# A change to a kernel

A Trainium2 kernel in raw Bass. Each change is traced through the code before it is run; then its result is given, and at the end why.

## The inputs

From the reference program:

~~~python
D_MODEL = 1024
BATCH = 1
SEQ = 1024
DEPTH = 1
DEC_BATCH = 1
DEC_SEQ = 512
PAST_LEN = 128
RWKV_HEAD = 64
RWKV_WIDTH = D_MODEL // 2
RWKV_HEADS = RWKV_WIDTH // RWKV_HEAD
DECAY_LORA = 64
ICLR_LORA = 64
GATE_LORA = 128
GN_EPS = 64e-5
MLA_HEADS = 8
QK_NOPE = 64
QK_ROPE = 32
V_HEAD = 64
Q_LORA = 768
KV_LORA = 256
ROPE_THETA = 10000.0
Q_BLOCK = 128
N_GROUPS = 4
EXPERTS_PER_GROUP = 8
N_EXPERTS = N_GROUPS * EXPERTS_PER_GROUP
TOP_K = 2
D_EXPERT = 256
MOE_BLOCK = 128
N_BRANCHES = 2
EPS = 1e-6
RWKV_COLS = 3 * RWKV_WIDTH + 2 * DECAY_LORA + 2 * ICLR_LORA + GATE_LORA
MLA_COLS = Q_LORA + KV_LORA + QK_ROPE
GATE_COLS = N_BRANCHES * D_MODEL
IN_COLS = RWKV_COLS + MLA_COLS + GATE_COLS
RWKV_SPLITS = (RWKV_WIDTH, 2 * RWKV_WIDTH, 3 * RWKV_WIDTH,
               3 * RWKV_WIDTH + DECAY_LORA, 3 * RWKV_WIDTH + 2 * DECAY_LORA,
               3 * RWKV_WIDTH + 2 * DECAY_LORA + ICLR_LORA,
               3 * RWKV_WIDTH + 2 * DECAY_LORA + 2 * ICLR_LORA)
~~~

The reference program's inputs, by name, type and shape:

~~~text
x_prompt: float32 [1, 1024, 1024]
x_sample: float32 [1, 512, 1024]
c_prompt: float32 [1, 1024]
c_sample: float32 [1, 1024]
w_ada: float32 [1, 1024, 6144]
b_ada: float32 [1, 6144]
norm1: float32 [1, 1024]
w_in: float32 [1, 1024, 5024]
shift_mu: float32 [1, 2, 1920]
decay_w0: float32 [1, 2, 512]
decay_up: float32 [1, 2, 64, 512]
iclr_a0: float32 [1, 2, 512]
iclr_up: float32 [1, 2, 64, 512]
gate_up: float32 [1, 128, 512]
k_k: float32 [1, 512]
k_a: float32 [1, 512]
r_k: float32 [1, 8, 64]
gn_w: float32 [1, 512]
gn_b: float32 [1, 512]
w_o_rwkv: float32 [1, 512, 1024]
q_a_norm: float32 [1, 768]
w_uq: float32 [1, 768, 768]
kv_a_norm: float32 [1, 256]
w_uk: float32 [1, 256, 512]
w_uv: float32 [1, 256, 512]
q_nope_norm: float32 [1, 64]
q_rope_norm: float32 [1, 32]
k_nope_norm: float32 [1, 64]
k_rope_norm: float32 [1, 32]
w_o_mla: float32 [1, 512, 1024]
b_merge: float32 [1, 2048]
w_out: float32 [1, 1024, 1024]
norm2: float32 [1, 1024]
w_rg: float32 [1, 1024, 4]
b_rg: float32 [1, 4]
w_re: float32 [1, 1024, 32]
b_re: float32 [1, 32]
w13: float32 [1, 32, 1024, 512]
w2: float32 [1, 32, 256, 1024]
~~~

## The kernel

This version passes the check below. Parts that the changes do not touch are left out, as marked.

~~~python
from contextlib import ExitStack
import numpy as np
import concourse.bass as bass
from concourse import mybir
ALU = mybir.AluOpType
ACT = mybir.ActivationFunctionType
AX = mybir.AxisListType
F32 = mybir.dt.float32
I32 = mybir.dt.int32
U32 = mybir.dt.uint32
F32R = mybir.dt.float32r
P = 128
D = 1024
DF = D // P
SEQS = (1024, 512)
TOK = sum(SEQS)
TT = TOK // P
NB = 512
NT = TOK // NB
EPS = 1e-6
COLS = {}
_n = 0
for _name, _w in (("norm1", 8), ("mu_prev", 24), ("mu_next", 24), ("b_merge", 16),
                  ("w0", 8), ("a0", 8), ("k_k", 4), ("k_a", 4), ("r_k", 4), ("gn_w", 4), ("gn_b", 4),
                  ("qa_norm", 6), ("kva_norm", 2), ("q_gain", 1), ("k_gain", 1)):
    COLS[_name] = (_n, _w)
    _n += _w
NCOLS = _n
SHIFT1, SCALE1, GATE1, SHIFT2, SCALE2, GATE2 = range(6)
N_SHIFTED = 24
N_GATES = 16
class Chain:
    def __init__(self, eng, sem, base=0, i=None, per=0):
        self.eng, self.sem, self.base, self.i, self.per, self.n = eng, sem, base, i, per, 0
    def value(self):
        v = self.base + self.n
        return v if self.i is None else self.i * self.per + v
    def __call__(self, ins):
        self.n += 1
        ins.then_inc(self.sem, 1)
        self.eng.wait_ge(self.sem, self.value())
    def end(self):
        assert self.i is None or self.n == self.per, (self.n, self.per)
def alone(eng, sem):
    eng.sem_inc(sem, 1)
class Scope:
    def __init__(self, nc, ctx):
        self.nc, self.ctx, self.sems = nc, ctx, []
        ctx.callback(self.clear)
    def clear(self):
        if self.sems:
            self.nc.clear_and_free_semaphores(self.sems)
            self.nc.all_engine_barrier()
    def sb(self, name, shape, dt=F32):
        return self.ctx.enter_context(self.nc.sbuf_tensor(name, shape, dt))
    def ps(self, name, shape, dt=F32):
        return self.ctx.enter_context(self.nc.psum_tensor(name, shape, dt))
    def sem(self, name):
        self.sems.append(self.nc.alloc_semaphore(name))
        return self.sems[-1]
def col(consts, name, k=0, n=None):
    first, width = COLS[name]
    return consts["cols"][:, first + k:first + (width if n is None else k + n)]
def split_product(nc, out, w, x, start, stop):
    nc.tensor.matmul(out, w[0], x[1], start=start, stop=False)
    nc.tensor.matmul(out, w[1], x[0], start=False, stop=False)
    return nc.tensor.matmul(out, w[0], x[0], start=False, stop=stop)
def keep_busy(nc, consts, out, n):
    for _ in range(n):
        nc.tensor.matmul(out, consts["ident"][:], consts["p_end"][:].rearrange("p d f n -> p (d f n)"), start=True, stop=True)
def load_constants(nc, dram, consts):
    with ExitStack() as ctx:
        s = Scope(nc, ctx)
        loaded = s.sem("constants_loaded")
        block = ctx.enter_context(nc.Block())
        @block.sync
        def _(sp):
            sp.dma_start(consts["cols"][:], dram["cols"][:, :]).then_inc(loaded, 16)
            sp.dma_start(consts["ident"][:], dram["ident"][:, :]).then_inc(loaded, 16)
            sp.dma_start(consts["ones"][:], dram["ones"][:, :]).then_inc(loaded, 16)
# ... lines 81 to 87 stand in the diff
        c_rows = s.sb("c_rows", [2 * DF, P])
        c_col = s.sb("c_col", [P, 2 * DF])
        c_tanh = s.sb("c_tanh", [P, 2 * DF])
        c_silu = s.sb("c_silu", [P, DF, GRP])
# ... lines 92 to 98 stand in the diff
        h = s.sb("h_tile32", [P, 2, DF, P])
        ps_c = s.ps("ps_c", [P, 512])
        ps_mod = s.ps("ps_mod", [P, 2, 512])
        ps_row = s.ps("ps_mod_row", [2, 512])
        ps_x = [s.ps(f"ps_x_turned{b}", [P, 2, 512]) for b in range(2)]
        names = ("c_in", "pick_in", "bias_in", "c_turned", "tanh", "cleared", "c_half", "silu", "parts_full", "parts_kept", "row_full", "rows", "rows_turned",
                 "mod", "scale1", "summed", "rms_in", "rms", "inverse", "normed", "turned", "h_dve", "h_act", "h_hi", "h_lo")
# ... lines 106 to 115 stand in the diff
        @block.sync
        def _(sp):
            def load_w(t):
                if t >= ADA:
                    sp.wait_ge(m["parts_full"], t - ADA + 1)
                sp.dma_start(w[:, t % ADA], dram["w_ada"][t]).then_inc(w_in[t % ADA], 16)
            sp.dma_start(c_rows[:], dram["c"][:, :]).then_inc(m["c_in"], 16)
# ... lines 123 to 129 stand in the diff
            for t in range(N):
                if t + ADA < N:
                    load_w(t + ADA)
                if t + ADA == N - 1:
# ... lines 134 to 140 stand in the diff
            for t in range(N):
                if t >= BUF:
                    pool.wait_ge(m["normed"], t - BUF + 1)
                pool.dma_start(x[:, t % BUF], dram["x"][P * t:P * t + P, :]).then_inc(x_in[t % BUF], 16)
            pool.wait_ge(first["loaded"][0], 16)
            nc.gpsimd.tensor_copy(first["high"][0][:], first["raw"][:, 0]).then_inc(first["hi_ready"][0], 1)
            pool.wait_ge(first["hi_ready"][0], 1)
            nc.gpsimd.tensor_tensor(first["low"][0][:], first["raw"][:, 0], first["high"][0][:].bitcast(F32), ALU.subtract).then_inc(first["split"][0], 1)
        @block.tensor
        def _(pe):
            pe.wait_ge(m["c_in"], 16)
            nc.tensor.transpose(ps_c[:, 0:2 * DF], c_rows[:], consts["ident"][0:2 * DF, 0:2 * DF]).then_inc(m["c_turned"], 1)
            def turn_rows(t):
                pe.wait_ge(m["normed"], t + 1)
                if t >= 2:
                    pe.wait_ge(m["h_dve"], t - 1)
                    pe.wait_ge(m["h_act"], t - 1)
                for f in range(DF):
                    mm = nc.tensor.transpose(ps_x[t % 2][:, f // HALF, P * (f % HALF):P * (f % HALF) + P], xn[:, t % 2, P * f:P * f + P], consts["ident"][:])
                mm.then_inc(m["turned"], 1)
            def partial(t):
                pe.wait_ge(w_in[t % ADA], 16 * (t // ADA) + 16)
                if t >= 2:
                    pe.wait_ge(m["parts_kept"], t - 1)
                for r in range(DF // 4):
                    for g in range(4):
                        mm = nc.tensor.matmul(ps_mod[GRP * g:GRP * g + GRP, t % 2], c_silu[:, 4 * r + g], w[:, t % ADA, 4 * r + g],
                                              start=(r == 0), stop=(r == DF // 4 - 1))
                mm.then_inc(m["parts_full"], 1)
            def sum_parts(t):
                pe.wait_ge(m["parts_kept"], t + 1)
                if t >= 1:
                    pe.wait_ge(m["rows"], t)
                nc.tensor.matmul(ps_row[:], pick[:], parts[:, t % 2], start=True, stop=True).then_inc(m["row_full"], 1)
            pe.wait_ge(m["silu"], 1)
            pe.wait_ge(m["pick_in"], 16)
            for t in range(NEED):
                partial(t)
                if t < 2:
                    turn_rows(t)
                sum_parts(t)
                pe.wait_ge(m["rows"], t + 1)
                for f in range(4):
                    at = 2 * (4 * t + f)
                    mm = nc.tensor.transpose(ps_c[:, 64 + at:64 + at + 2], rows[:, 512 * t + P * f:512 * t + P * f + P], consts["ident"][0:2, 0:2])
                mm.then_inc(m["rows_turned"], 1)
            for t in range(NEED, N):
                for i in beside[t]:
                    if i + 2 < N:
                        turn_rows(i + 2)
                partial(t)
                if t > NEED:
                    sum_parts(t - 1)
            sum_parts(N - 1)
        @block.scalar
        def _(act):
            act.wait_ge(m["c_turned"], 1)
            nc.scalar.activation(c_tanh[:], ps_c[:, 0:2 * DF], ACT.Tanh, scale=0.5).then_inc(m["tanh"], 1)
            def squares(t):
                act.wait_ge(x_in[t % BUF], 16 * (t // BUF) + 16)
                if t >= 2:
                    act.wait_ge(m["turned"], t - 1)
                nc.scalar.activation(xn[:, t % 2], x[:, t % BUF], ACT.Square, accum_out=ss[:, t % 2, 0:1]).then_inc(m["summed"], 1)
                act.wait_ge(m["rms_in"], t + 1)
                nc.scalar.activation(ss[:, t % 2, 1:2], ss[:, t % 2, 0:1], ACT.Sqrt).then_inc(m["rms"], 1)
            def modulate(t):
                q = int(t >= SEQS[0] // P)
                act.wait_ge(m["turned"], t + 1)
                if t >= 2:
                    act.wait_ge(m["h_lo"], t - 1)
                for f in range(HALF, DF):
                    ins = nc.scalar.activation(h[:, t % 2, f], ps_x[t % 2][:, 1, P * (f - HALF):P * (f - HALF) + P], ACT.Identity,
                                               bias=mod[:, SHIFT1, q, f:f + 1], scale=consts["scale1"][:, q, f:f + 1])
                ins.then_inc(m["h_act"], 1)
            def high(t):
                act.wait_ge(m["h_act"], t + 1)
                act.wait_ge(m["h_dve"], t + 1)
                nc.scalar.copy(h_hi[:, :, toks(t)], h[:, t % 2]).then_inc(m["h_hi"], 1)
            def keep_parts(t):
                act.wait_ge(m["parts_full"], t + 1)
                if t >= 2:
                    act.wait_ge(m["row_full"], t - 1)
                nc.scalar.copy(parts[:, t % 2], ps_mod[:, t % 2]).then_inc(m["parts_kept"], 1)
            squares(0)
            squares(1)
            for t in range(NEED):
                keep_parts(t)
                if t == 1:
                    squares(2)
            act.wait_ge(m["scale1"], 1)
            for t in range(NEED, N):
                for i in beside[t]:
                    modulate(i)
                    if i + 3 < N:
                        squares(i + 3)
                    high(i)
                if t > NEED:
                    keep_parts(t - 1)
            keep_parts(N - 1)
        @block.vector
        def _(dve):
            V = nc.vector
            dve.wait_ge(m["tanh"], 1)
            V.tensor_scalar(c_col[:], ps_c[:, 0:2 * DF], 0.5, None, ALU.mult).then_inc(m["c_half"], 1)
            dve.wait_ge(m["c_half"], 1)
            dve.wait_ge(m["cleared"], 1)
            V.scalar_tensor_tensor(out=c_silu[:, :, 0:2].rearrange("p k q -> p q k"), in0=c_tanh[:].rearrange("p (q k) -> p q k", q=2), scalar=1.0,
                                   in1=c_col[:].rearrange("p (q k) -> p q k", q=2), op0=ALU.add, op1=ALU.mult).then_inc(m["silu"], 1)
            def normalise(t):
                c = t % 2
                dve.wait_ge(m["summed"], t + 1)
                V.tensor_scalar(ss[:, c, 0:1], ss[:, c, 0:1], 1.0 / D, EPS, ALU.mult, ALU.add).then_inc(m["rms_in"], 1)
                dve.wait_ge(m["rms"], t + 1)
                V.reciprocal(ss[:, c, 1:2], ss[:, c, 1:2]).then_inc(m["inverse"], 1)
                dve.wait_ge(m["inverse"], t + 1)
                if t >= 2:
                    dve.wait_ge(m["turned"], t - 1)
                V.tensor_scalar(xn[:, c], x[:, t % BUF], ss[:, c, 1:2], None, ALU.mult).then_inc(m["normed"], 1)
            def modulate(t):
                q = int(t >= SEQS[0] // P)
                dve.wait_ge(m["turned"], t + 1)
                if t >= 2:
                    dve.wait_ge(m["h_lo"], t - 1)
                for f in range(HALF):
                    ins = V.tensor_scalar(h[:, t % 2, f], ps_x[t % 2][:, 0, P * f:P * f + P], consts["scale1"][:, q, f:f + 1],
                                          mod[:, SHIFT1, q, f:f + 1], ALU.mult, ALU.add)
                ins.then_inc(m["h_dve"], 1)
            def low(t):
                dve.wait_ge(m["h_hi"], t + 1)
# ... lines 270 to 280 stand in the diff
                    normalise(2)
            dve.wait_ge(m["rows_turned"], NEED)
            V.tensor_copy(mod[:, 0:2].rearrange("p j q f -> p j f q"), ps_c[:, 64:64 + 8 * NEED].rearrange("p (j f q) -> p j f q", j=2, q=2)).then_inc(m["mod"], 1)
            dve.wait_ge(m["mod"], 1)
            for q in range(2):
                ins = V.tensor_tensor(consts["scale1"][:, q], mod[:, SCALE1, q], col(consts, "norm1"), ALU.mult)
            ins.then_inc(m["scale1"], 1)
            dve.wait_ge(m["scale1"], 1)
            for t in range(NEED, N):
                for i in beside[t]:
                    modulate(i)
                    if i >= 1:
                        low(i - 1)
                    if i + 3 < N:
                        normalise(i + 3)
                if t > NEED + 1:
                    add_bias(t - 2)
            low(N - 1)
            add_bias(N - 2)
            add_bias(N - 1)
CH = 64
RF = 4
RT, KT_, VT, WD, AD, GD = 0, 4, 8, 12, 13, 14
PB = 256
DECAY = float(np.exp(-0.5))
def project_in_and_operands(nc, dram, consts, h_hi, h_lo):
    L, R = SEQS
    W = TOK + 1
    starts = (1, 513, L + 2)
    with ExitStack() as ctx:
        s = Scope(nc, ctx)
        PAIRS = (N_SHIFTED + N_GATES) // 2
        FIRST = PAIRS - TT
        assert 2 * FIRST > GD
        w = consts["w_in"]["raw"]
        w_hi = consts["w_in"]["high"] + [s.sb("w_in_high1", [P, DF, P], F32R)]
        w_lo = consts["w_in"]["low"] + [s.sb("w_in_low1", [P, DF, P], F32R)]
        row = s.sb("p_row", [P, 2, TOK + 3])
        mix = s.sb("p_mixed", [P, W])
        mu_c = s.sb("mu_centre", [P, N_SHIFTED])
        up_w = s.sb("decay_up", [P, RF * P])
        up_a = s.sb("iclr_up", [P, RF * P])
        reset = s.sb("chunk_reset", [P, RF * P])
        gather = s.sb("gather_heads", [P, RF, 2 * RF])
        spread = s.sb("spread_heads", [P, RF, P])
        half_w0 = s.sb("half_w0", [P, 8])
        half_a0 = s.sb("half_a0", [P, 8])
        inv8 = s.sb("kk_inverse_norm", [P, P])
        r_k_in = s.sb("prep_r_k", [P, 2, 8, P])
        wa_in = s.sb("prep_w_a", [P, 2, 2, P])
        WIDE = [P, RF, P]
        kk_raw, kk, kka, k1, cum, kd, ba = (s.sb(n, WIDE) for n in ("kk_raw", "kk", "k_times_ka", "k_rest", "cum_decay", "k_d", "kk_a"))
        sq = cum
        th_w, th_a, e_ex, p_in = ([s.sb(f"{n}{d}", WIDE) for d in range(2)] for n in ("tanh_w", "tanh_a", "e_ex", "p_in"))
        e_in = [s.sb("e_in0", WIDE), th_w[1]]
        p_ex, p_inv = e_ex, e_in
        outs = s.sb("wkv_out", [P, 2, 2, RF, 4, CH])
        ps = s.ps("ps_in", [P, 2, NT, NB])
        ps_w = s.ps("ps_w", WIDE)
        ps_a = s.ps("ps_a", WIDE)
        ps_8, ps_n = ps_w, ps_a
        hi_ready, w_split, w_loaded = (consts["w_in"][n] for n in ("hi_ready", "split", "loaded"))
        full = [[s.sem(f"in_full{b}{n}") for n in range(NT)] for b in range(2)]
        copied = [s.sem(f"in_copied{b}") for b in range(2)]
        mixed, mix_stored, ready, own = (s.sem("in_" + n) for n in ("mixed", "stored", "ready", "own"))
        names = ("consts_in", "halves", "kk_raw_ready", "twd_ready", "sq_ready", "norm_summed", "sqrt_ready", "kk_ready", "w_full", "a_full",
                 "thw_ready", "tha_ready", "e_ready", "exp_ready", "ends_ready", "pool_out", "dve_out", "kka_ready", "kd_parts", "inv_ready", "spread_full")
        m = {n: s.sem("prep_" + n) for n in names}
        in_loaded = [s.sem(f"prep_loaded{b}") for b in range(2)]
        out_stored = [s.sem(f"prep_stored{d}") for d in range(2)]
        block = ctx.enter_context(nc.Block())
        def bc(name, k=0):
            return col(consts, name, k, RF).unsqueeze(2).to_broadcast(WIDE)
# ... lines 354 to 443 left out
        def _(pe):
            def product(i, b, n):
# ... lines 446 to 449 left out
                for k in range(DF):
                    at = slice(NB * n, NB * n + NB)
# ... lines 452 to 469 left out
            def decay_and_rate(t, d):
# ... lines 471 to 478 left out
                hw, ha = slice(64 * d, 64 * d + 64), slice(64 * (1 - d), 64 * (1 - d) + 64)
# ... lines 480 to 665 left out
def wkv_scan(nc, dram, consts):
    with ExitStack() as ctx:
        s = Scope(nc, ctx)
        H = HEADS
        N = TT
# ... lines 671 to 714 left out
        def half(g):
            return slice(64 * g, 64 * g + 64)
        def quad(c, b):
            return slice(64 * c + 32 * b, 64 * c + 32 * b + 32)
        def hh(g, f):
            return g * RF + f
        def pair(c):
            return slice(2 * CH * c, 2 * CH * c + 2 * CH)
# ... lines 723 to 1084 left out
        def _(dve):
# ... lines 1086 to 1107 left out
            def whole_inverse(i):
                dve.wait_ge(m["cross_full"], i + 1)
                dve.wait_ge(m["inv_parts"], i + 1)
                for d, (at, sign) in enumerate(((slice(BLK, CH), blk[:, 2:3]), (slice(0, BLK), blk[:, 3:4]))):
                    hs = slice(H * d, H * d + H)
# ... lines 1113 to 1189 left out
ATT_FIRST = ((HEADS, slice(0, 512)), (0, slice(0, 512)), (HEADS, slice(512, 1024)), (HEADS + 1, slice(0, 512)), (1, slice(0, 512)), (HEADS + 1, slice(512, 1024)))
def att_raw(consts):
    return consts["room"][0:HD, 4096:4096 + 512 * ATT_RAW].rearrange("p (b t) -> p b t", t=512)
def mla_project(nc, dram, consts):
    with ExitStack() as ctx:
# ... lines 1195 to 1199 left out
        N = TT
# ... lines 1201 to 1242 left out
        def tok(t):
            return slice(P * t, P * t + P)
# ... lines 1245 to 1462 left out
        def _(dve):
# ... lines 1464 to 1468 left out
            def add_squares(t):
# ... lines 1470 to 1472 left out
                for b, at in enumerate((slice(0, QF), slice(QF, L))):
# ... lines 1474 to 1571 left out
def attention(nc, dram, consts, om_t):
    with ExitStack() as ctx:
        s = Scope(nc, ctx)
        QT, RAW = 2, ATT_RAW
# ... lines 1576 to 1596 left out
        rows = [(0, t, K0) for t in range(0, K0, QT)] + [(SEQS[0], K0 + t, K1) for t in range(0, K1, QT)]
        groups = [(pair,) + row for pair in range(PAIRS) for row in rows]
        of_group = lambda nk: [((j,), h) for j in range(QT) for h in range(2)] if nk == K0 else [(tuple(range(QT)), h) for h in range(2)]
        units = [(g,) + unit for g, group in enumerate(groups) for unit in of_group(group[3])]
        N, G = len(units), len(groups)
        first_unit = [next(n for n, unit in enumerate(units) if unit[0] == g) for g in range(G)] + [N]
        U0 = first_unit[K0 // QT]
        UP = first_unit[len(rows)]
# ... lines 1605 to 1610 left out
        half_0, half_1, last = slice(0, 512), slice(512, 1024), slice(SEQS[0], TOK)
# ... lines 1612 to 1645 left out
        def _(pe):
# ... lines 1647 to 1674 left out
            def values(g, i):
                pair, t0, t, nk = groups[g]
                if g % len(rows) == 0 and i == 0:
# ... lines 1678 to 1748 left out
        def _(dve):
# ... lines 1750 to 1763 left out
            def keep_turned(n):
# ... lines 1765 to 1769 left out
                keys = slice(4, 8) if len(js) == 1 else slice(0, 4)
# ... lines 1771 to 1804 left out
def finish_and_merge(nc, dram, consts, om_t, merged):
    with ExitStack() as ctx:
# ... lines 1807 to 1809 left out
        N = TOK // PB
# ... lines 1811 to 1840 left out
        cols = lambda n: slice(NB * n, NB * n + NB)
        toks = lambda j: slice(PB * j, PB * j + PB)
# ... lines 1843 to 2087 left out
                if u == half + 10:
                    oa_low(2)
def w13_slot(merged, n):
    return merged[:, :, NB * n:NB * n + NB]
def output_and_router(nc, dram, consts, merged, logits):
    with ExitStack() as ctx:
        s = Scope(nc, ctx)
        w_hi, w_lo = s.sb("w_out_high", [P, DF, D], F32R), s.sb("w_out_low", [P, DF, D], F32R)
        w2 = consts["w2_tile"]
        w_now = w2[:].rearrange("p b k d -> p (b k) d")
        w_r = s.sb("w_router", [P, DF, ROUTER])
        b_r = s.sb("b_router", [P, ROUTER])
        rows = s.sb("mod_broadcast", [P, 2, 3, D])
        stage_hi, stage_lo = s.sb("merged_high", [P, 2, DF, P], F32R), s.sb("merged_low", [P, 2, DF, P], F32R)
        x = s.sb("x_again", [P, 2, D])
        h2 = s.sb("h2_tile", [P, 2, D])
        h2_t = s.sb("h2_turned", [P, DF, P])
        st = s.sb("x1_stat", [P, 2, 3])
        norm2 = h2_t[:].rearrange("p k t -> p (k t)")
        ps = [s.ps(f"ps_out{b}", [P, 2, 512]) for b in range(2)]
        ps_t = s.ps("ps_h2_t", [P, 2, 512])
        ps_r = s.ps("ps_router", [P, 512])
        m = {n: s.sem("out_" + n) for n in ("router_in", "norm_in", "own", "gain2", "hi_ready", "staged", "full", "scaled", "x1_ready", "squared", "sqrt_in",
                                            "sqrt", "inverse", "h2_scaled", "h2_ready", "t_full", "t_copied", "r_full", "r_done", "w_hi_ready", "w_split", "tables_in")}
        w_loaded = [s.sem(f"w_out_loaded{b}") for b in range(4)]
        x_loaded = [s.sem(f"out_x_loaded{b}") for b in range(2)]
        rows_loaded = [s.sem(f"out_rows{q}") for q in range(2)]
        x1_stored = [s.sem(f"x1_stored{n}") for n in range(NT)]
        pad_stored = s.sem("y_pad_stored")
        h2_stored = [s.sem(f"h2_stored{b}") for b in range(2)]
        block = ctx.enter_context(nc.Block())
        PER = TT // NT
        seq = lambda t: int(t >= SEQS[0] // P)
        tile = lambda t: merged[:, :, P * t:P * t + P]
        by_chunk = lambda ap: ap.rearrange("p (k c) -> p k c", k=DF)
        @block.sync
        def _(sp):
            def load_weights(k):
                sp.dma_start(w_now[:, k % 4], dram["w_out"][:, k]).then_inc(w_loaded[k % 4], 16)
            def load_x(t):
                sp.dma_start(x[:, t % 2], dram["x"][P * t:P * t + P, :]).then_inc(x_loaded[t % 2], 16)
            def load_expert(n):
                sp.wait_ge(x1_stored[n], 16 * PER)
                if n == 0:
                    sp.wait_ge(pad_stored, 16)
                for h in range(2):
                    sp.dma_start(w13_slot(merged, n)[:, DF // 2 * h:DF // 2 * h + DF // 2], dram["w13"][n + 1, :, DF // 2 * h:DF // 2 * h + DF // 2]).then_inc(consts["w13_in"][n][h], 16)
            for k in range(4):
                load_weights(k)
            for k in range(4, DF):
                sp.wait_ge(m["w_split"], k - 3)
                load_weights(k)
            for t in range(2):
                load_x(t)
            for t in range(TT):
                sp.wait_ge(m["h2_ready"], t + 1)
                sp.dma_start(dram["h2"][P * t:P * t + P, :], h2[:, t % 2]).then_inc(h2_stored[t % 2], 16)
                sp.wait_ge(m["x1_ready"], t + 1)
                sp.dma_start(by_chunk(dram["y"][P * t:P * t + P, :]), tile(t)).then_inc(x1_stored[t // PER], 16)
                if t == 0:
                    sp.dma_start(by_chunk(dram["y"][TOK:TOK + P, :]), tile(t)).then_inc(pad_stored, 16)
                if t + 2 < TT:
                    load_x(t + 2)
                if t < 2:
                    sp.wait_ge(m["w_split"], DF)
                    sp.dma_start(w2[:, t], dram["w2"][t]).then_inc(consts["w2_in"][t], 16)
                if t % PER == 1 and t > PER:
                    load_expert(t // PER - 1)
            load_expert(NT - 1)
            sp.wait_ge(pad_stored, 16)
            for b in range(2):
                sp.wait_ge(h2_stored[b], 16 * (TT // 2))
# ... lines 2160 to 2166 stand in the diff
                    pool.dma_start(rows[:, q, j], dram["mod_rows"][row:row + DF, :].rearrange("f p -> (f p)").partition_broadcast(P)).then_inc(rows_loaded[q], 16)
            pool.dma_start(w_r[:], dram["w_router"][:, :, :]).then_inc(m["router_in"], 16)
            pool.dma_start(consts["tables"][:], dram["tables"][:, :]).then_inc(m["tables_in"], 16)
            pool.dma_start(b_r[:], dram["b_router"][:].partition_broadcast(P)).then_inc(m["router_in"], 16)
        @block.tensor
        def _(pe):
            def part(t, n, k):
                b, at = t % 2, slice(512 * n, 512 * n + 512)
                return split_product(nc, ps[b][:, n], (stage_hi[:, b, k], stage_lo[:, b, k]), (w_hi[:, k, at], w_lo[:, k, at]),
                                     start=(k == 0), stop=(k == DF - 1))
            def half(t, n):
                for k in range(DF):
                    mm = part(t, n, k)
                return mm
            def first_tiles():
                pe.wait_ge(m["staged"], 2)
                for k in range(DF):
                    pe.wait_ge(m["w_split"], k + 1)
                    for t in range(2):
                        for n in range(2):
                            mm = part(t, n, k)
                        if k == DF - 1:
                            mm.then_inc(m["full"], 1)
            def turn(t):
                pe.wait_ge(m["h2_ready"], t + 1)
                if t > 0:
                    pe.wait_ge(m["t_copied"], t)
                for k in range(DF):
                    mm = nc.tensor.transpose(ps_t[:, k // 4, P * (k % 4):P * (k % 4) + P], h2[:, t % 2, P * k:P * k + P], consts["ident"][:])
                mm.then_inc(m["t_full"], 1)
            def route(t):
                pe.wait_ge(m["t_copied"], t + 1)
                if t > 0:
                    pe.wait_ge(m["r_done"], t)
                for k in range(DF):
                    mm = nc.tensor.matmul(ps_r[:, 0:ROUTER], h2_t[:, k], w_r[:, k], start=(k == 0), stop=(k == DF - 1))
                mm.then_inc(m["r_full"], 1)
            keep_busy(nc, consts, ps_t[:, 0, 0:2 * RF * TOK // CH], 10)
            first_tiles()
            turn(0)
            for t in range(2, TT):
                pe.wait_ge(m["staged"], t + 1)
                pe.wait_ge(m["x1_ready"], t - 1)
                half(t, 0)
                if t == 2:
                    pe.wait_ge(m["router_in"], 32)
                route(t - 2)
                half(t, 1).then_inc(m["full"], 1)
                turn(t - 1)
            route(TT - 2)
            turn(TT - 1)
            route(TT - 1)
        @block.scalar
        def _(act):
            def stage_high(t):
                if t >= 2:
                    act.wait_ge(m["full"], t - 1)
                nc.scalar.copy(stage_hi[:, t % 2], tile(t)).then_inc(m["hi_ready"], 1)
            def copy_turned(t):
                act.wait_ge(m["t_full"], t + 1)
                if t == 0:
                    act.wait_ge(m["gain2"], 2)
                else:
                    act.wait_ge(m["r_full"], t)
                nc.scalar.copy(h2_t[:].rearrange("p (a k) t -> p a (k t)", a=2), ps_t[:]).then_inc(m["t_copied"], 1)
            stage_high(0)
            stage_high(1)
            for k in range(DF):
                act.wait_ge(w_loaded[k % 4], 16 * (k // 4) + 16)
                nc.scalar.copy(w_hi[:, k], w_now[:, k % 4]).then_inc(m["w_hi_ready"], 1)
            for t in range(TT):
                b = t % 2
# ... lines 2239 to 2252 left out
        def _(dve):
# ... lines 2254 to 2265 left out
            for q in range(2):
                dve.wait_ge(rows_loaded[q], 48)
                nc.vector.tensor_tensor(rows[:, q, 2], rows[:, q, 2], norm2, ALU.mult).then_inc(m["gain2"], 1)
            dve.wait_ge(m["router_in"], 32)
            for t in range(TT):
                b, q = t % 2, seq(t)
                dve.wait_ge(m["full"], t + 1)
                nc.vector.tensor_tensor(tile(t).rearrange("p (a k) c -> p a k c", a=2), ps[b][:].rearrange("p a (k c) -> p a k c", c=P),
                                        rows[:, q, 0].rearrange("p (a k c) -> p a k c", a=2, c=P), ALU.mult).then_inc(m["scaled"], 1)
# ... lines 2275 to 2280 left out
                nc.vector.tensor_scalar(st[:, b, 1:2], st[:, b, 0:1], 1.0 / D, EPS, ALU.mult, ALU.add).then_inc(m["sqrt_in"], 1)
# ... lines 2282 to 2286 left out
                nc.vector.scalar_tensor_tensor(out=by_chunk(h2[:, b]), in0=tile(t), scalar=st[:, b, 2:3], in1=by_chunk(rows[:, q, 2]),
                                               op0=ALU.mult, op1=ALU.mult).then_inc(m["h2_scaled"], 1)
                dve.wait_ge(m["h2_scaled"], t + 1)
                nc.vector.tensor_tensor(h2[:, b], h2[:, b], rows[:, q, 1], ALU.add).then_inc(m["h2_ready"], 1)
# ... lines 2291 to 2310 left out
def route_and_experts(nc, dram, consts, merged, logits, weight):
    with ExitStack() as ctx:
# ... lines 2313 to 2320 left out
        gates = s.sb("gate2_broadcast", [P, 2, D])
        row_gate = s.sb("row_gate", [P, 2, D])
# ... lines 2323 to 2327 left out
        xb = s.sb("xb", [P, 2, D])
# ... lines 2329 to 2332 left out
        yb = s.sb("yb_tile", [P, 2, D])
# ... lines 2334 to 2368 left out
        ks = lambda h: slice(HK * h, HK * h + HK)
# ... lines 2370 to 2493 left out
            nc.tensor.matmul(ranks, table("before"), hots.rearrange("p t e -> p (t e)"), start=True, stop=False)
# ... lines 2495 to 2649 left out
        def _(dve):
# ... lines 2651 to 2663 left out
            for g in range(G):
                part_e = slice(g * PER_GROUP, (g + 1) * PER_GROUP)
# ... lines 2666 to 2668 left out
            for g in range(G):
                part_e = slice(g * PER_GROUP, (g + 1) * PER_GROUP)
# ... lines 2671 to 2718 left out
            for k in range(TOP):
                c = slice(T * k, T * k + T)
# ... lines 2721 to 2732 left out
            do(V.scalar_tensor_tensor(out=place, in0=place, scalar=-1.0, in1=place_part, op0=ALU.add, op1=ALU.add))
            do(V.scalar_tensor_tensor(out=place, in0=vacant, scalar=float(TOK), in1=place, op0=ALU.mult, op1=ALU.add))
            V.tensor_copy(row_from[:], place).then_inc(m["ids"], 1)
            do(V.scalar_tensor_tensor(out=place_part, in0=vacant, scalar=no_row[:], in1=place, op0=ALU.mult, op1=ALU.add))
            do(V.tensor_copy(row_to[:], place_part))
            do(V.tensor_scalar(place_part, place, float(SEQS[0]), None, ALU.is_ge))
            do(V.tensor_tensor(row_w[:, :, 1], place_part, ps_ids[:, BLOCKS:2 * BLOCKS], ALU.mult))
            do(V.tensor_tensor(row_w[:, :, 0], ps_ids[:, BLOCKS:2 * BLOCKS], row_w[:, :, 1], ALU.subtract))
            dve.sem_inc(m["row_weights"], 1)
            do(V.tensor_tensor(ended, table("over_no").unsqueeze(2).to_broadcast([P, OVER, E]), ends.unsqueeze(1).to_broadcast([P, OVER, E]), ALU.is_ge))
            do(V.tensor_reduce(block_e[:, 0:OVER], ended, AX.X, ALU.add))
            do(V.tensor_scalar(block_e[:, 0:OVER], block_e[:, 0:OVER], float(E - 1), None, ALU.min))
            do(V.tensor_copy(block_e[:, OVER:OVER + 1], ends[:, E - 1:E]))
            V.tensor_copy(block_i[:], block_e).then_inc(m["blocks"], 1)
            dve.wait_ge(m["blocks"], 1)
            dve.sem_inc(m["routed"], 1)
            def rows_low(t, b):
                dve.wait_ge(m["x_hi"], t + 1)
                if isinstance(t, int) and t < PLAIN:
                    dve.sem_inc(m["x_lo"], 1)
                    return
                V.tensor_tensor(xt_lo[:, b].rearrange("p (a k) t -> p a (k t)", a=2), ps_xy[b][:],
                                xt_hi[:, b].bitcast(F32).rearrange("p (a k) t -> p a (k t)", a=2), ALU.subtract).then_inc(m["x_lo"], 1)
            def weights_low(t, b, h):
                dve.wait_ge(m["w_hi"], 2 * t - 2 * PLAIN + (h + 1))
                V.tensor_tensor(w_lo[b][:, ks(h)], w13_at[slot(t, b)][:, ks(h)], w_hi[b][:, ks(h)].bitcast(F32), ALU.subtract).then_inc(m["w_lo"], 1)
            def gate(t, b):
                dve.wait_ge(m["tanh"], t + 1)
                V.scalar_tensor_tensor(out=th[:], in0=th[:], scalar=1.0, in1=ps_h[b][:, 0:D_EXPERT], op0=ALU.add, op1=ALU.mult).then_inc(m["gated"], 1)
                dve.wait_ge(m["gated"], t + 1)
                if not isinstance(t, int) or t >= 1:
                    dve.wait_ge(m["ht_full"], t)
                V.scalar_tensor_tensor(out=hid[:], in0=th[:], scalar=0.5, in1=ps_h[b][:, D_EXPERT:2 * D_EXPERT], op0=ALU.mult,
                                       op1=ALU.mult).then_inc(m["hidden"], 1)
            def keep_output(t, b):
                dve.wait_ge(m["y_full"], t + 1)
                if not isinstance(t, int) or t >= 2:
                    dve.wait_ge(stored[b], turn_no(t, b) - 16)
                dve.wait_ge(m["row_gated"], t + 1)
                V.tensor_tensor(yb[:, b].rearrange("p (a x) -> p a x", a=2), ps_xy[b][:], row_gate[:, b].rearrange("p (a x) -> p a x", a=2), ALU.mult).then_inc(m["y_kept"], 1)
            rows_low(0, 0)
            for t in range(STATIC):
                b = t % 2
                if t + 1 < STATIC:
                    rows_low(t + 1, 1 - b)
                    if t + 1 >= PLAIN:
                        weights_low(t + 1, 1 - b, 1)
                gate(t, b)
                if PLAIN <= t + 2 < STATIC:
                    weights_low(t + 2, b, 0)
                if t >= 1:
                    keep_output(t - 1, 1 - b)
            keep_output(STATIC - 1, 1)
            def body(i, ts):
                for b in range(2):
                    rows_low(ts[b], b)
                for b in range(2):
                    for h in range(2):
                        weights_low(ts[b], b, h)
                for b in range(2):
                    gate(ts[b], b)
                for b in range(2):
                    keep_output(ts[b], b)
            over_pairs(dve, body)
def encoder(nc, dram):
    with ExitStack() as ctx:
        s = Scope(nc, ctx)
        consts = {
            "cols": s.sb("cols", [P, NCOLS]),
            "ident": s.sb("ident", [P, P]),
            "ones": s.sb("ones", [P, P]),
            "mod": s.sb("mod", [P, 6, 2, DF]),
            "scale1": s.sb("scale1", [P, 2, DF]),
# ... lines 2806 to 2812 stand in the diff
            h_hi, h_lo = hs.sb("h_t_high", [P, DF, TOK], F32R), hs.sb("h_t_low", [P, DF, TOK], F32R)
            consts["w_in"] = {"raw": hs.sb("w_in_tile", [P, 2, DF, P]), "high": [hs.sb("w_in_high0", [P, DF, P], F32R)],
                              "low": [hs.sb("w_in_low0", [P, DF, P], F32R)]}
            for n in ("loaded", "hi_ready", "split"):
                consts["w_in"][n] = [hs.sem(f"w_in_{n}{b}") for b in range(2)]
            modulation_and_norm(nc, dram, consts, h_hi, h_lo)
            project_in_and_operands(nc, dram, consts, h_hi, h_lo)
        consts["latents_then_v"] = s.sb("latents_then_v", [P, 1024])
        consts["latents_in"] = s.sem("latents_in")
        consts["att_raw_in"] = [s.sem(f"att_raw_in{b}") for b in range(ATT_RAW)]
        wkv_scan(nc, dram, consts)
        consts["w13_in"] = [[s.sem(f"moe_w13_in{n}{h}") for h in range(2)] for n in range(NT + 2)]
        merged = s.sb("merged_t", [P, DF, TOK])
        consts["room"] = merged[:].rearrange("p k t -> p (k t)")
        mla_project(nc, dram, consts)
        logits = s.sb("logits", [P, TT, ROUTER])
        consts["tables"] = s.sb("tables", [P, NTABLES])
        with ExitStack() as inner:
            i = Scope(nc, inner)
            om_t = i.sb("om_t", [P, RF, TOK])
            attention(nc, dram, consts, om_t)
            finish_and_merge(nc, dram, consts, om_t, merged)
        consts["w2_tile"] = s.sb("w2_tile", [P, 2, D_EXPERT // P, D])
        consts["w2_in"] = [s.sem(f"moe_w2_in{b}") for b in range(2)]
        output_and_router(nc, dram, consts, merged, logits)
        weight = s.sb("weight", [P, TOP, TT])
        route_and_experts(nc, dram, consts, merged, logits, weight)
INTERNAL = {
    "mod_rows": (96, P),
    "p_t": (N_SHIFTED, P, TOK),
    "gates": (N_GATES, P, TOK),
    "wkv_in": (2, TT, P, 2, RF, 4 * CH),
    "wkv_y": (2, TT, P, HEADS * CH),
    "qk_t": (2 * HEADS, HD, TOK),
    "v_mla": (TT, P, 512),
    "h2": (TOK, D),
}
INTERNAL_TYPES = {}
def _tiles(w, width):
    K, M = w.shape
    return np.ascontiguousarray(w.reshape(K // P, P, M // width, width).transpose(2, 1, 0, 3))
def _lay_out(inputs):
    a = {k: np.asarray(v) for k, v in inputs.items()}
    one = {k: v[0] for k, v in a.items() if k not in ("x_prompt", "x_sample", "c_prompt", "c_sample")}
    out = {"x": np.concatenate([a["x_prompt"][0], a["x_sample"][0]])}
    out["c"] = np.concatenate([a["c_prompt"], a["c_sample"]]).reshape(2 * DF, P)
    out["w_ada"] = _tiles(one["w_ada"], 512)
    out["mod_pick"] = np.tile(np.eye(32, 2, dtype=np.float32), (4, 1))
    out["b_ada"] = one["b_ada"].reshape(-1, 512)
    w_in = one["w_in"]
    rw, q, kv, rope = 1920, 768, 256, 32
    wide = np.zeros((D, P), w_in.dtype)
    wide[:, 64:96] = w_in[:, rw + q + kv:rw + q + kv + rope]
    out["w_in"] = _tiles(np.concatenate([w_in[:, :rw], wide, w_in[:, rw:rw + q + kv], w_in[:, rw + q + kv + rope:]], 1), P)
    def columns(v, width):
        v = v.reshape(-1)
        full = np.zeros((width, P), np.float32)
        full.reshape(-1)[:v.size] = v
        return full.T
    gain = lambda a, b: np.concatenate([one[a], one[b]])
    parts = {
        "norm1": one["norm1"], "mu_prev": one["shift_mu"][0], "mu_next": one["shift_mu"][1],
        "b_merge": one["b_merge"], "w0": one["decay_w0"], "a0": one["iclr_a0"], "k_k": one["k_k"], "k_a": one["k_a"],
        "r_k": one["r_k"], "gn_w": one["gn_w"], "gn_b": one["gn_b"], "qa_norm": one["q_a_norm"], "kva_norm": one["kv_a_norm"],
        "q_gain": gain("q_nope_norm", "q_rope_norm"), "k_gain": gain("k_nope_norm", "k_rope_norm"),
    }
    out["cols"] = np.ascontiguousarray(np.concatenate([columns(parts[k], w) for k, (_, w) in COLS.items()], 1))
    out["ident"] = np.eye(P, dtype=np.float32)
    out["ones"] = np.ones((P, P), np.float32)
    more_layouts(out, one)
    return out
def more_layouts(out, one):
# ... lines 2885 to 2889 left out
    rows = lambda w: np.ascontiguousarray(w.reshape(-1, P, w.shape[-1]).transpose(1, 0, 2))
    out["w_out"] = rows(one["w_out"])
    out["w_router"] = rows(np.concatenate([one["w_rg"], one["w_re"]], 1))
# ... lines 2893 to 2895 left out
    out["w2"] = np.ascontiguousarray(one["w2"].reshape(EXPERTS, D_EXPERT // P, P, D).transpose(0, 2, 1, 3))
# ... lines 2897 to 2903 left out
    out["w_uq"] = rows(one["w_uq"])
    out["w_uk"] = rows(one["w_uk"])
    out["w_uv"] = rows(one["w_uv"])
# ... lines 2907 to 2928 left out
def kernel(**inputs):
# ... lines 2930 to 2933 left out
    dram = {k: nc.dram_tensor(f"in_{k}", v.shape, mybir.dt.from_np(v.dtype), kind="ExternalInput").ap() for k, v in arrays.items()}
    for k, shape in INTERNAL.items():
        dram[k] = nc.dram_tensor(k, shape, INTERNAL_TYPES.get(k, F32), kind="Internal").ap()
    dram["y"] = nc.dram_tensor("y", (TOK + P, D), F32, kind="ExternalOutput").ap()
# ... lines 2938 to 2941 left out
~~~

## The check

Each version is built for the chip and then run in the instruction-level simulator with its race detector on. The run must end, and the outputs must be finite and agree with the reference within bounds. A version can fail by a data race, a semaphore race, a deadlock, NaN or inf, wrong values, a read of memory that it has not written, or a refusal by the build. The simulator fills memory that was never written with NaN and refuses most reads of bytes that still belong to an earlier tile. The race detector takes semaphore waits and drains, with what follows from them, as order. Queue order serves between TensorE's matmuls and transposes, except in the row-tile case below; on another engine it does not order a compute instruction's write after an earlier compute instruction's read, whatever the distance. It also counts as data races, when nothing orders them, two engines on one PSUM bank and 32-partition quadrant, reads included; two matmuls from different row tiles of one tiling mode into one bank and quadrant; and two Pool instructions in which different Q7 cores both read or both write the same 16 partitions, the cores being counted from each operand's start partition. A wait on an engine's compute instruction covers its earlier compute instructions. Most reads of SBUF or PSUM bytes last written under another tensor's name are refused, padding included.

## Change 1, to the kernel above

~~~diff
--- before.py
+++ after.py
@@ -81,7 +81,7 @@
             sp.wait_ge(loaded, 48)
 def modulation_and_norm(nc, dram, consts, h_hi, h_lo):
     mod = consts["mod"]
-    BUF, ADA, GRP, NEED = 3, 2, 32, 4
+    BUF, ADA, GRP, NEED, RING = 3, 3, 32, 4, 4
     first = consts["w_in"]
     with ExitStack() as ctx:
         s = Scope(nc, ctx)
@@ -92,7 +92,7 @@
         w = s.sb("w_ada_tile", [P, ADA, DF, 512])
         parts = s.sb("mod_parts", [P, 2, 512])
         pick = s.sb("mod_pick", [P, 2])
-        rows = s.sb("mod_rows_sb", [2, 6 * D])
+        rows = s.sb("mod_rows_sb", [2, RING * 512])
         x = s.sb("x_tile", [P, BUF, D])
         ss = s.sb("x_ss", [P, 2, 2])
         xn = s.sb("x_normed", [P, 2, D])
@@ -106,10 +106,11 @@
         m = {n: s.sem("mod_" + n) for n in names}
         w_in = [s.sem(f"w_ada_in{b}") for b in range(ADA)]
         x_in = [s.sem(f"x_in{b}") for b in range(BUF)]
+        bias_in = [s.sem(f"mod_bias_in{b}") for b in range(RING)]
         block = ctx.enter_context(nc.Block())
         N = TT
         assert N * 512 == 6 * D
-        tile = lambda t: slice(512 * t, 512 * t + 512)
+        tile = lambda t: slice(512 * (t % RING), 512 * (t % RING) + 512)
         toks = lambda t: slice(P * t, P * t + P)
         beside = {4: [0, 1], 5: [2], 6: [3, 4], 7: [5], 8: [6, 7], 9: [8], 10: [9, 10], 11: [11]}
         HALF = DF // 2
@@ -123,7 +124,12 @@
             load_w(0)
             sp.dma_start(pick[:], dram["mod_pick"][:, :]).then_inc(m["pick_in"], 16)
             for q in range(2):
-                sp.dma_start(rows[q:q + 1, :], dram["b_ada"].rearrange("(a j) x -> a (j x)", a=1)).then_inc(m["bias_in"], 16)
+                sp.dma_start(rows[q:q + 1, :], dram["b_ada"][0:RING].rearrange("(a j) x -> a (j x)", a=1)).then_inc(m["bias_in"], 16)
+            def load_bias(t):
+                sp.wait_ge(consts["mod_stored"][t % RING], 16 * (t // RING))
+                sp.wait_ge(m["rows_turned"], min(t - RING, NEED - 1) + 1)
+                for q in range(2):
+                    sp.dma_start(rows[q:q + 1, tile(t)], dram["b_ada"][t:t + 1, :]).then_inc(bias_in[t % RING], 16)
             for t in range(1, ADA):
                 load_w(t)
             by_row = dram["mod_rows"].rearrange("(j q f) p -> j q (f p)", j=6, q=2)
@@ -134,7 +140,9 @@
                     for b in range(2):
                         sp.dma_start(first["raw"][:, b], dram["w_in"][b]).then_inc(first["loaded"][b], 16)
                 sp.wait_ge(m["rows"], t + 1)
-                sp.dma_start(by_row[t // 2, :, 512 * (t % 2):512 * (t % 2) + 512], rows[:, tile(t)]).then_inc(consts["mod_stored"], 16)
+                sp.dma_start(by_row[t // 2, :, 512 * (t % 2):512 * (t % 2) + 512], rows[:, tile(t)]).then_inc(consts["mod_stored"][t % RING], 16)
+                if 0 <= t - 1 and t - 1 + RING < N:
+                    load_bias(t - 1 + RING)
         @block.gpsimd
         def _(pool):
             nc.gpsimd.memset(c_silu[:], 0.0).then_inc(m["cleared"], 1)
@@ -270,11 +278,11 @@
                 V.tensor_tensor(h_lo[:, :, toks(t)], h[:, t % 2], h_hi[:, :, toks(t)].bitcast(F32), ALU.subtract).then_inc(m["h_lo"], 1)
             def add_bias(t):
                 dve.wait_ge(m["row_full"], t + 1)
+                dve.wait_ge(m["bias_in"], 32) if t < RING else dve.wait_ge(bias_in[t % RING], 32 * (t // RING))
                 one = 1.0 if t // 2 in (SCALE1, SCALE2) else 0.0
                 V.scalar_tensor_tensor(out=rows[:, tile(t)], in0=ps_row[:], scalar=one, in1=rows[:, tile(t)], op0=ALU.add, op1=ALU.add).then_inc(m["rows"], 1)
             normalise(0)
             normalise(1)
-            dve.wait_ge(m["bias_in"], 32)
             for t in range(NEED):
                 add_bias(t)
                 if t == 1:
@@ -2160,7 +2168,8 @@
         @block.gpsimd
         def _(pool):
             pool.dma_start(norm2, dram["norm2"][:].partition_broadcast(P)).then_inc(m["norm_in"], 16)
-            pool.wait_ge(consts["mod_stored"], 16 * TT)
+            for b in range(4):
+                pool.wait_ge(consts["mod_stored"][b], 4 * TT)
             for q in range(2):
                 for j, part in enumerate((GATE1, SHIFT2, SCALE2)):
                     row = (part * 2 + q) * DF
@@ -2806,7 +2815,7 @@
             "half_merge": s.sb("half_merge", [P, N_GATES]),
             "p_end": s.sb("p_end", [P, 2, RF, TOK // CH]),
         }
-        consts["mod_stored"] = s.sem("mod_stored")
+        consts["mod_stored"] = [s.sem(f"mod_stored{b}") for b in range(4)]
         load_constants(nc, dram, consts)
         with ExitStack() as inner:
             hs = Scope(nc, inner)
~~~

### Trace

1. Hunks in order.
 (a) Constants: `ADA` goes 2→3, and `RING = 4` is new. `w` becomes [P,3,8,512], and `w_in` holds three semaphores.
 (b) `rows` shrinks from [2,6144] to [2,2048].
 (c) Four new semaphores `bias_in[b]`; `tile(t)` now wraps modulo 4.
 (d) The initial bias DMA covers `b_ada[0:4]` only; `load_bias(t)` is new.
 (e) Each store of `rows` increments `mod_stored[t % 4]`; `load_bias(t+3)` follows for some t.
 (f) The vector wait on `m["bias_in"]` moves into `add_bias`, with a second form for t ≥ 4.
 (g) The Pool wait in `output_and_router` becomes four waits of `4 * TT`.
 (h) `consts["mod_stored"]` becomes a list of four.

2. Space. `w` grows by 8·512·4 = 16384 bytes per partition and `rows` shrinks by 4096·4 = 16384 bytes. The net is zero, so `x` and everything after it keep their offsets. Semaphores grow by one `w_in`, four `bias_in` and three `mod_stored`. The modulation scope prints 25 + 3 + 3 + 4 = 35, far from the 256 of a core.

3. The weight ring. `load_w(t)` for t ≥ 3 waits `parts_full >= t - 2`, so `partial(t-3)`, the last reader of slot t%3, is complete. First trip: t=0 issues `load_w(3)` after `parts_full >= 1`. Middle: t=5 issues `load_w(8)` into slot 2 after `parts_full >= 6`, and partial(5) used slot 2. Last: t=8 issues `load_w(11)` into slot 2 after `parts_full >= 9`. PE waits `16 * (t // ADA) + 16`: tile 3 wants 32 on slot 0, tile 11 wants 64 on slot 2. Each slot gets four DMAs, 64 in all. Two DMAs of one slot cannot be in flight together, because partial(t-3) waited for the earlier one in full.

4. The early load of `first["raw"]`. `t + ADA == N - 1` is now t = 8, once. `raw` is printed as its own tensor in the outer scope, and its first printed reader is Pool after `first["loaded"][0] >= 16`. Nothing printed touches it earlier, so the one-trip shift is harmless.

5. Shapes of the bias DMAs. `b_ada` is (12,512); `[0:RING]` rearranged gives (1,2048) against `rows[q:q+1, :]` of (1,2048). `b_ada[t:t+1, :]` is (1,512) against a 512-column slice. Sync issues plain copies into SBUF, which is legal. PE reads `rows[:, 512 * t + P * f ...]` only for t < 4, ending at column 2048, inside the tensor.

6. Which bias loads are issued? The guard `0 <= t - 1 and t - 1 + RING < N` holds for t = 1..8, giving `load_bias(4)` to `load_bias(11)`, each once. Together with the initial load, all twelve tiles have bias before `add_bias`.

7. Does an `add_bias` see its own bias? t < 4: `m["bias_in"] >= 32` covers both initial DMAs. t = 4: `bias_in[0] >= 32`, filled by the two DMAs of `load_bias(4)`. t = 7: `bias_in[3] >= 32`. t = 8: `bias_in[0] >= 64`. t = 11: `bias_in[3] >= 64`. The Trainium skill's DMA page says only the full count means all data has landed, and that two in-flight DMAs can fill each other's count. Here both DMAs of a pair are wanted in full, so 32 cannot be met by part of them. The next pair on the slot comes only after a store of this slot's tile, which follows `rows`, hence follows the vector wait.

8. Could a bias DMA overwrite a slot still in use? The users of slot t%4 for tile t-4 are `add_bias(t-4)`, the PE transposes (tiles 0..3 only) and the store DMA. `load_bias(4)` runs in trip 1 after `rows >= 2`, then `mod_stored[0] >= 16` (store 0 complete) and `rows_turned >= 1` (transposes of tile 0). `load_bias(7)` in trip 4 waits `mod_stored[3] >= 16` and `rows_turned >= 4`. `load_bias(8)` in trip 5 waits `mod_stored[0] >= 32`, i.e. stores 0 and 4. `load_bias(11)` waits `mod_stored[3] >= 32`. All three readers are covered by `sp.wait_ge(m["rows_turned"], min(t - RING, NEED - 1) + 1)`, the store wait, and the earlier `rows` wait.

9. Semaphore order on `mod_stored`. Could 16 on slot 0 come from store 4, or 32 from store 8? Store 4 is issued in trip 4, after the trip 1 wait for store 0; store 8 in trip 8, after the trip 5 wait for store 4. At most one store per slot is pending. The total per slot is 3·16 = 48, and Pool waits `4 * TT` = 48 on each of four, so all twelve stores precede its reads of `mod_rows`.

10. Deadlock, with Sync now blocking more. In trip t it waits `parts_full >= t+1`, `rows >= t+1`, then store t-1 and `rows_turned >= min(t, 4)`. The PE increments `rows_turned` for tile t-1 after `rows >= t`, without any need of a later Sync item: trip 3 wants `rows_turned >= 3`, produced right after `add_bias(2)`. Weight tile 4 is issued in trip 1 after `rows >= 1`. `add_bias(4)` needs `load_bias(4)` of trip 1, which needs only `rows >= 2`. In the later part, `add_bias(t)` needs Sync trip t-3, hence `rows >= t-2`, satisfied by `add_bias(t-3)`. `partial(t)` needs trip t-3's load, hence `rows >= t-3`; `add_bias(t-4)` stands in vector trip t-2. The order always points backwards.

11. End of the scope. Stores 8..11 are not waited for inside this block. Do they read other addresses than before? Old tiles 8..11 lay 16384 bytes into `rows`. The new `rows` starts 16384 bytes later because of `w`, and slots 0..3 fall on those same bytes. Stores 0..7 are waited for by `load_bias`. Thus nothing in flight at the end reads a place that it did not read before, and the exposure to the next scope does not grow. The new `bias_in` semaphores are all awaited at 64 by `add_bias(8..11)` before the clear.

12. Other users of `mod_stored`. The list would break a `wait_ge` in a left-out line, but the only printed uses are the ones changed. Left-out lines cannot be judged. Name clashes: `mod_bias_in` and `mod_bias_in0..3` differ, and `mod_stored0..3` match nothing else printed.

13. Weighing. No fault was found. The riskiest new access is the bias DMA into a slot whose previous row is still being stored; `sp.wait_ge(consts["mod_stored"][t % RING], 16 * (t // RING))` closes it, with `rows_turned` for the PE readers. The residual doubt lies in unprinted code. The forecast is a pass.

Verdict before the run: it passes the check (chance of passing: 90 in 100).

### Result

The version passed the check. It also gave the right result on a Trainium2 chip.

## Why change 1 passed

A near version failed with a semaphore race:

~~~text
SemaphoreRace: SP (I-100) waits for semaphore $100 mod_stored >= 16, which can be met by SP (I-94) (incremented it to 16) and also by SP (I-98) (incremented it to 32): on hardware the wait may pass after either.
~~~

From that version to this one (the hunks that bear on the fault; 3 others are left out):

~~~diff
--- before.py
+++ after.py
@@ -126,8 +127,8 @@
                 sp.dma_start(rows[q:q + 1, :], dram["b_ada"][0:RING].rearrange("(a j) x -> a (j x)", a=1)).then_inc(m["bias_in"], 16)
             def load_bias(t):
-                sp.wait_ge(consts["mod_stored"], 16 * (t - RING) + 16)
+                sp.wait_ge(consts["mod_stored"][t % RING], 16 * (t // RING))
                 sp.wait_ge(m["rows_turned"], min(t - RING, NEED - 1) + 1)
                 for q in range(2):
-                    sp.dma_start(rows[q:q + 1, tile(t)], dram["b_ada"][t:t + 1, :]).then_inc(m["bias_in"], 16)
+                    sp.dma_start(rows[q:q + 1, tile(t)], dram["b_ada"][t:t + 1, :]).then_inc(bias_in[t % RING], 16)
             for t in range(1, ADA):
                 load_w(t)
@@ -140,5 +141,5 @@
                         sp.dma_start(first["raw"][:, b], dram["w_in"][b]).then_inc(first["loaded"][b], 16)
                 sp.wait_ge(m["rows"], t + 1)
-                sp.dma_start(by_row[t // 2, :, 512 * (t % 2):512 * (t % 2) + 512], rows[:, tile(t)]).then_inc(consts["mod_stored"], 16)
+                sp.dma_start(by_row[t // 2, :, 512 * (t % 2):512 * (t % 2) + 512], rows[:, tile(t)]).then_inc(consts["mod_stored"][t % RING], 16)
                 if 0 <= t - 1 and t - 1 + RING < N:
                     load_bias(t - 1 + RING)
@@ -2814,5 +2816,5 @@
             "p_end": s.sb("p_end", [P, 2, RF, TOK // CH]),
         }
-        consts["mod_stored"] = s.sem("mod_stored")
+        consts["mod_stored"] = [s.sem(f"mod_stored{b}") for b in range(4)]
         load_constants(nc, dram, consts)
         with ExitStack() as inner:
~~~

The new bias row t goes into the slot whose earlier row, t-4, a store may still be reading. The easiest break is therefore the store wait before the bias DMA.

`sp.wait_ge(consts["mod_stored"][t % RING], 16 * (t // RING))` keeps it right. In trip 1 `load_bias(4)` waits for 16 on semaphore 0, and only store 0 has been issued there. Store 4 comes in trip 4. `load_bias(8)` waits for 32 in trip 5, after stores 0 and 4, and store 8 comes in trip 8. So a count on one semaphore has one possible last increment.

The near version incremented one `mod_stored` from every store and waited `16 * (t - RING) + 16`. In trip 1 that is 16 while stores 0 and 1 are both issued. The message names `mod_stored >= 16`, with I-94 and I-98 as the SP increments to 16 and 32: likely stores 0 and 1.

The rule is in the message and in the Trainium skill's DMA page: two DMAs in flight on one semaphore can fill each other's count, so each in-flight slot that is waited for alone needs its own. By that page the near version could overwrite a row still being read on a chip (not run).

The trace in hindsight. Step 9 decided it: one pending store per slot, counted through trips 1, 4, 5 and 8; step 8 placed the same wait before each bias load. Step 10 has a false aside: `load_bias(4)` "needs only `rows >= 2`". It also waits `mod_stored[0] >= 16` and `rows_turned >= 1`, as step 8 says, and trip 1 waits `parts_full >= 2` before `load_w(4)`; all of these are met without a later Sync item, so the conclusion stands. The result settles, for the simulator, the doubt about left-out lines in step 12; the chip run gave the right result.

To carry over. When a whole buffer becomes a ring refilled by DMA, list for each wait which DMAs on that semaphore can already be in flight; give each slot its own semaphore, so that no DMA in flight that the wait does not count can meet it.
